# A change to a kernel

A Trainium2 kernel in Tile. Each change is traced through the code before it is run; then its result is given, and at the end why.

## The inputs

From the reference program:

~~~python
D_MODEL = 1024
BATCH = 1
SEQ = 1024
DEPTH = 1
MEM_LEN = 256
M_HEADS = 4
M_DQK = 128
M_DV = 256
CHUNK = 128
CONV_K = 4
D_HEADS = 8
D_HD = 64
D_DV = 2 * D_HD
Q_BLOCK = 128
C_HEADS = 4
C_DQK = 128
C_DV = 256
D_FF = 4 * D_MODEL
N_BRANCH = 3
EPS = 1e-6
M_QK_W = M_HEADS * M_DQK
M_V_W = M_HEADS * M_DV
D_Q_W = D_HEADS * 2 * D_HD
D_V_W = D_HEADS * D_DV
C_Q_W = C_HEADS * C_DQK
C_V_W = C_HEADS * C_DV
IN_SPLIT_SIZES = (M_QK_W, M_QK_W, M_V_W, M_HEADS, M_HEADS, M_V_W, D_Q_W, D_Q_W, D_V_W, C_Q_W)
IN_COLS = sum(IN_SPLIT_SIZES)
kernel_name = 'hybrid_mlstm_diffattn_memxattn_block'
_drawn_inputs = setup_inputs
def setup_inputs(seed: int = 0) -> dict:
    key = jax.random.key(seed)
    ks = iter(jax.random.split(key, 40))
    def nrm(shape, scale):
        return scale * jax.random.normal(next(ks), shape, jnp.float32)
    def gain(shape):
        return 1.0 + nrm(shape, 0.02)
    L = DEPTH
    return {
        'x': nrm((BATCH, SEQ, D_MODEL), 1.0),
        'mem': nrm((BATCH, MEM_LEN, D_MODEL), 1.0),
        'norm_mix_g': gain((L, D_MODEL)),
        'w_in': nrm((L, D_MODEL, IN_COLS), D_MODEL ** -0.5),
        'b_igate': nrm((L, M_HEADS), 0.1),
        'b_fgate': jnp.linspace(3.0, 6.0, M_HEADS, dtype=jnp.float32)[None, :] + nrm((L, M_HEADS), 0.1),
        'conv_w': nrm((L, CONV_K, 2 * M_QK_W), CONV_K ** -0.5),
        'conv_b': nrm((L, 2 * M_QK_W), 0.02),
        'm_norm_g': gain((L, M_V_W)),
        'dq_norm_g': gain((L, D_HD)),
        'dk_norm_g': gain((L, D_HD)),
        'lam_q1': nrm((L, D_HD), 0.1),
        'lam_k1': nrm((L, D_HD), 0.1),
        'lam_q2': nrm((L, D_HD), 0.1),
        'lam_k2': nrm((L, D_HD), 0.1),
        'subln_g': gain((L, D_DV)),
        'cq_norm_g': gain((L, C_DQK)),
        'ck_norm_g': gain((L, C_DQK)),
        'mem_norm_g': gain((L, D_MODEL)),
        'w_mem_kv': nrm((L, D_MODEL, C_Q_W + C_V_W), D_MODEL ** -0.5),
        'w_gate': nrm((L, D_MODEL, N_BRANCH * D_MODEL), D_MODEL ** -0.5),
        'b_gate': nrm((L, N_BRANCH * D_MODEL), 0.02),
        'w_proj_m': nrm((L, M_V_W, D_MODEL), M_V_W ** -0.5),
        'w_proj_d': nrm((L, D_V_W, D_MODEL), D_V_W ** -0.5),
        'w_proj_c': nrm((L, C_V_W, D_MODEL), C_V_W ** -0.5),
        'w_out': nrm((L, D_MODEL, D_MODEL), D_MODEL ** -0.5),
        'norm_mlp_g': gain((L, D_MODEL)),
        'w_up': nrm((L, D_MODEL, D_FF), D_MODEL ** -0.5),
        'w_down': nrm((L, D_FF, D_MODEL), D_FF ** -0.5),
    }
def setup_inputs(seed=0):
    import zlib
    import numpy as np
    out = dict(_drawn_inputs(seed))
    spreads = {}
    factors = {'norm_mix_g': 2.979,
     'b_igate': 64.0,
     'conv_b': 61.391,
     'm_norm_g': 46.861,
     'dq_norm_g': 6.212,
     'dk_norm_g': 6.11,
     'lam_k2': 3.673,
     'subln_g': 34.201,
     'cq_norm_g': 8.0,
     'ck_norm_g': 8.0,
     'mem_norm_g': 8.0,
     'b_gate': 8.0,
     'norm_mlp_g': 8.98}
    for name, (base, spread) in spreads.items():
        noise = np.random.default_rng([zlib.crc32(name.encode()), seed]).standard_normal(out[name].shape)
        drawn = base * np.exp(spread * noise) if base else spread * noise
        out[name] = __import__('jax').numpy.asarray(drawn.astype(out[name].dtype))
    for name, factor in factors.items():
        out[name] = (out[name] * factor).astype(out[name].dtype)
    return out
~~~

## The kernel

This version passes the check below. Parts that the changes do not touch are left out, as marked.

~~~python
import math
from contextlib import ExitStack, contextmanager
import numpy as np
import concourse.bass as bass
import concourse.tile as tile
from concourse import mybir
from concourse.masks import make_identity
F32 = mybir.dt.float32
F32R = mybir.dt.float32r
AF = mybir.ActivationFunctionType
ALU = mybir.AluOpType
AX = mybir.AxisListType
PSUM = bass.MemoryType.PSUM
P = 128
D = 1024
S = 1024
NT = 8
NK = 8
EPS = 1e-6
NEG = -1.0e30
# ... lines 21 to 27 stand in the diff
    def __init__(self, enter, name):
        self.pools = [enter(name=f"{name}{i}", bufs=1, space=PSUM) for i in range(8)]
    def tile(self, shape, dt, tag, name):
        return self.pools[int(tag[-1])].tile(shape, dt, tag=tag, name=name)
def line(pool, shape, dt, tag, name):
    if len(shape) > 2 or shape[1] % 32 == 0:
        return pool.tile(shape, dt, tag=tag, name=name)
    return pool.tile([shape[0], -(-shape[1] // 32) * 32], dt, tag=tag, name=name)[:, 0 : shape[1]]
class Ring:
    def __init__(self, pools):
        self.pools, self.i = pools, -1
    def tile(self, *a, **k):
        self.i += 1
        return self.pools[self.i % len(self.pools)].tile(*a, **k)
class InOrder:
    def __init__(self, tc, eng):
        self.tc, self.eng = tc, eng
    def __getattr__(self, n):
        f = getattr(self.eng, n)
        def g(*a, **k):
            return self.tc.keep_in_program_order(f(*a, **k))
        return g
class Layer:
    def __init__(self, tc, a, out):
        self.tc, self.nc, self.a, self.out = tc, tc.nc, a, out
        self.V, self.A, self.S = tc.nc.vector, tc.nc.scalar, tc.nc.sync
        self.gw, self.graw, self.gate_n, self.gdone = [], {}, 0, 0
        self.n = 0
    def name(self, s):
        self.n += 1
        return f"{s}_{self.n}"
    pinned, defer = False, None
    nmm, kmm = 0, 2
    def pin(self, ins):
        if self.pinned:
            self.tc.keep_in_program_order(ins)
    def mm(self, out, l, r, start, stop):
        self.pin(self.nc.tensor.matmul(out, l, r, start=start, stop=stop))
    def transpose(self, out, x):
        self.pin(self.nc.tensor.transpose(out, x, self.ident))
    def other_tile(self):
        return self.pmm.tile([P, 512], F32, tag=f"mm{1 - self.nmm}", name=self.name("pr"))
    def po_tile(self):
        return self.ptp.tile([P, 512], F32, tag="tp", name=self.name("po"))
    def split2(self, hi, lo, src):
        self.A.copy(hi, src)
        low = lambda: self.V.tensor_sub(lo, src, f32(hi))
        if self.defer is None:
            low()
        else:
            self.defer.append(low)
    def split(self, hi, lo, src, scale=None):
        nc = self.nc
        if scale is None:
            nc.scalar.copy(hi, src)
            nc.vector.tensor_sub(lo, src, f32(hi))
        else:
            nc.scalar.activation(hi, src, AF.Copy, scale=scale)
            nc.vector.scalar_tensor_tensor(out=lo, in0=src, scalar=scale, in1=f32(hi), op0=ALU.mult, op1=ALU.subtract)
    def mm3(self, out, l, r, first, last):
        mm = self.mm
        mm(out, l[0], r[0], start=first, stop=False)
        mm(out, l[0], r[1], start=False, stop=False)
        mm(out, l[1], r[0], start=False, stop=last)
    @contextmanager
    def rings(self, *spec):
        with ExitStack() as c:
            yield [
                Ring([c.enter_context(self.tc.tile_pool(name=f"{n}{i}", bufs=1)) for i in range(k)]) for n, k in spec
            ]
    def rsqrt_mean(self, r, ss, width, n):
        g = self.nc.gpsimd
        g.tensor_scalar(r, ss, 1.0 / width, EPS, op0=ALU.mult, op1=ALU.add)
        g.tensor_tensor(out=r, in0=r, in1=self.mhalf[:, 0:n], op=ALU.pow)
    def load_w(self, src, n, kper):
        nc = self.nc
        nk = src.shape[1]
        out = []
        for k0 in range(0, nk, kper):
            raw = self.rp.tile([P, kper * n], F32, tag="raw", name=self.name("raw"))
# ... lines 108 to 117 left out
        return self.ptp.tile([P, 512], F32, tag="tp", name=self.name("tp"))
# ... lines 119 to 143 left out
    def consts(self, tmp):
# ... lines 145 to 149 left out
        raw = tmp.tile([P, P], F32, name="vraw")
# ... lines 151 to 160 left out
        self.dv = cp.tile([P, 40], F32, name="dv")
        d = self.dv
# ... lines 163 to 181 left out
            r = self.rp.tile([P, kper * n], F32, tag="raw", name=self.name("raw"))
# ... lines 183 to 202 left out
    def phase_x(self, kv, tmp):
# ... lines 204 to 351 left out
        d = self.dv
# ... lines 353 to 367 left out
    def branch_c(self, pool, room):
# ... lines 369 to 374 left out
        def stream():
# ... lines 376 to 391 left out
            for _ in range(32):
                next(self.gates)
# ... lines 394 to 411 left out
            V.scalar_tensor_tensor(out=mx[:, 4:8], in0=mx[:, 0:4], scalar=-1.0, in1=r4, op0=ALU.mult, op1=ALU.mult)
            pr[t] = [sc, mx]
        def exps(t):
            sc, mx = pr[t]
            r4 = Q[t][1]
            pe = pool.tile([P, D], F32, tag="cpe", name=self.name("cpe"))
            for h in range(4):
                s = slice(h * 256, (h + 1) * 256)
                A.activation(
                    pe[:, s], sc[:, s], AF.Exp, bias=mx[:, 4 + h : 5 + h], scale=r4[:, h : h + 1],
                    accum_out=mx[:, 8 + h : 9 + h],
                )
            pr[t] = [pe, mx]
        def probs(t):
            pe, mx = pr[t]
            V.reciprocal(mx[:, 8:12], mx[:, 8:12])
            p4 = pe.rearrange("p (h m) -> p h m", h=4)
            e = V if t == NT - 1 else nc.gpsimd
            e.tensor_mul(p4, p4, mx[:, 8:12].unsqueeze(2).broadcast_to([P, 4, 256]))
        def ptr(hf, h, j):
            pt = self.tp_tile()
            for i in range(4):
                c = h * 256 + j * P
                self.transpose(pt[:, i * P : (i + 1) * P], pr[hf * 4 + i][0][:, c : c + P])
            t = pool.tile([P, 2, 512], F32R, tag="cpT", name=self.name("cpT"))
            self.split2(t[:, 0], t[:, 1], pt)
            pT[hf, h, j] = t
        def values(hf, h):
            sc = self.sc_tile()
            for v in range(2):
                c = h * 256 + v * P
                for j in range(2):
                    self.mm3(
                        sc[:, v * 512 : v * 512 + 512], (self.mv[:, j, 0, c : c + P], self.mv[:, j, 1, c : c + P]),
                        (pT[hf, h, j][:, 0], pT[hf, h, j][:, 1]), j == 0, j == 1,
                    )
            for v in range(2):
                y = pool.tile([P, 512], F32, tag="y", name=self.name("yc"))
                if v == 0 and hf:
                    A.copy(y, sc[:, 0:512])
                else:
                    V.tensor_copy(y, sc[:, v * 512 : v * 512 + 512])
                self.store_y(2, h * 2 + v, hf, y)
        items = []
        add = lambda p, f, *x: items.append((p, lambda: f(*x)))
        for t in range(NT):
            b = 8 * t + 17 - 2 * (t == 7)
            add(b, scores, t)
            add(8 * t + 12, turn, t)
            add(b + 4 - (t == 7), exps, t)
            add(b + 9 - (t == 7), probs, t)
        for k in range(NK):
            add(41 + 2 * k + k // 2, self.gate_load)
        self.wqk, self.wv = {}, {}
        def begin():
            room()
            self.early = self.pieces(self.wv, 3, self.a["wmv3"], 264, 4)
        add(72, begin)
        for p in (78, 80, 82, 84, 86, 88, 90, 92):
            add(p, lambda: next(self.early))
        b4 = ((58, 64), (66, 69), (70, 74), (75, 79)), ((84, 87), (87, 90), (90, 93), (93, 96))
        for hf in range(2):
            for h in range(4):
                b, c = b4[hf][h]
                add(b, ptr, hf, h, 0)
                add(b + 1, ptr, hf, h, 1)
                add(c, values, hf, h)
        self.weave(stream(), items)
        self.pinned = False
        self.S, self.V, self.A = nc.sync, nc.vector, nc.scalar
    def gate_fetch(self, n):
        if n < NG * NK and n not in self.graw:
            g, k = divmod(n, NK)
            r = self.grp.tile([P, 512], F32, tag="raw", name=self.name("raw"))
            self.S.dma_start(r.rearrange("p (k n) -> p k n", k=2), self.a["wgate"][g][:, k : k + 2, :])
            self.graw[n], self.graw[n + 1] = r[:, 0:256], r[:, 256:512]
    def gate_load(self):
        n = self.gate_n
        if n == NG * NK:
# ... lines 491 to 497 stand in the diff
        self.gw.append((t[:, 0], t[:, 1]))
        self.gate_n = n + 1
    def gate_steps(self, runs):
        nc = self.nc
        g = 0
        for run in runs:
            for r in range(run):
                while self.gate_n < (g + 1) * NK:
                    self.gate_load()
                w = self.gw[g * NK : g * NK + NK]
                for q in range(4):
                    m, hf = divmod(q, 2)
                    ft = g * 2 + m
                    s = slice(hf * 512, (hf + 1) * 512)
                    c = slice(m * P, (m + 1) * P)
                    ps = self.mm_tile()
                    for k in range(NK):
                        self.mm3(ps, (w[k][0][:, c], w[k][1][:, c]), (self.hT[:, k, 0, s], self.hT[:, k, 1, s]), k == 0, k == NK - 1)
                        at = (3, 7, 11, 15, 19, 23, 26, 30)
                        if r < run - 1 and q * NK + k in at and self.gate_n < (g + 2) * NK:
                            self.gate_load()
                        self.gdone = (g * 4 + q) * NK + k + 1
                        if k < NK - 1:
                            yield
                    t = self.gpool.tile([P, 512], F32, tag="gt", name=self.name("gt"))
                    self.A.activation(t, ps, AF.Tanh, bias=self.bg[:, ft : ft + 1], scale=0.5)
                    (self.A if g == NG - 2 else nc.sync).dma_start(self.gdr[ft, :, s], t)
                    yield
                g += 1
    def weave(self, stream, items):
        items = sorted(items, key=lambda i: i[0])
        pos = 0
        for _ in stream:
            pos += 1
            while items and items[0][0] <= pos:
                items.pop(0)[1]()
        for _, f in items:
            f()
    def m_gates(self, pool, gi, gf, ps):
        nc = self.nc
        V = nc.vector
        W = 32
        def tl(n):
            return pool.tile([W, P], F32, name=n)
        self.transpose(ps[0:W, 0:P], gi)
        self.transpose(ps[0:W, P : 2 * P], gf)
        i_, f_ = ps[0:W, 0:P], ps[0:W, P : 2 * P]
        e, u, w, s, b, aa, ca = (tl(n) for n in ("g_e", "g_u", "g_w", "g_s", "g_b", "g_a", "g_c"))
        g, z = ca, e
        nc.scalar.activation(e, f_, AF.Abs)
        nc.scalar.activation(e, e, AF.Exp, scale=-1.0)
        V.tensor_scalar_add(u, e, 2.0)
        V.reciprocal(u, u)
        V.tensor_mul(u, u, e)
        V.tensor_mul(w, u, u)
        V.tensor_scalar(s, w, 1.0 / 15, 1.0 / 13, op0=ALU.mult, op1=ALU.add)
        yield
        for c in (11, 9, 7, 5, 3, 1):
            V.tensor_mul(s, s, w)
            V.tensor_scalar_add(s, s, 1.0 / c)
        V.scalar_tensor_tensor(out=s, in0=s, scalar=2.0, in1=u, op0=ALU.mult, op1=ALU.mult)
        V.scalar_tensor_tensor(out=s, in0=f_, scalar=0.0, in1=s, op0=ALU.min, op1=ALU.subtract)
        V.memset(z, 0.0)
        yield
        V.tensor_tensor_scan(b, s, z, 0.0, op0=ALU.add, op1=ALU.add)
        V.tensor_sub(aa, i_, b)
        V.tensor_tensor_scan(ca, aa, aa, NEG, op0=ALU.max, op1=ALU.max)
        two = pool.tile([W, 2], F32, name="g_two")
        V.tensor_copy(two[:, 0:1], ca[:, P - 1 : P])
        V.tensor_copy(two[:, 1:2], b[:, P - 1 : P])
        dr = nc.dram_tensor("g_dr", (W, 2), F32).ap()
        nc.sync.dma_start(dr, two)
        am = pool.tile([4, 8, 2], F32, name="g_am")
        nc.sync.dma_start(am, dr.rearrange("(t h) c -> h t c", h=4))
        yield
        am2 = pool.tile([4, 2, 8], F32, name="g_am2")
        V.tensor_copy(am2[:, 0], am[:, :, 0])
        V.tensor_copy(am2[:, 1], am[:, :, 1])
        m = pool.tile([4, 9], F32, name="g_m")
# ... lines 577 to 625 left out
    def m_first(self, gp, sxp, wop, evp, pbk):
# ... lines 627 to 642 left out
        units = [(self.gdr, 2 * g, a["wgq"][g - NG]) for g in range(NG, 12)]
# ... lines 644 to 684 left out
        gt = sxp[3].tile([P, 8, 2, 256], F32R, tag="sx", name=self.name("gws"))
        class GW:
            i = -1
            def tile(_, *x, **k):
                _.i += 1
                return gt[:, _.i]
# ... lines 691 to 730 left out
        for _ in range(32):
            next(self.gates)
# ... lines 733 to 798 left out
    def branch_m(self, pool, tail):
# ... lines 800 to 812 left out
                raw = self.rp.tile([P, 512], F32, tag="raw", name=self.name("raw"))
# ... lines 814 to 996 left out
        filler = self.gates
# ... lines 998 to 1054 left out
        raw = {}
        def load(hd, k):
            r = self.rp.tile([P, 768], F32, tag="raw", name=self.name("raw"))
# ... lines 1058 to 1073 left out
    def d_gemm(self, pool, kv):
        nc = self.nc
        V, A = self.V, self.A
        self.after, self.prep = [], []
        kls = [pool.tile([P, 2, 512], F32R, tag=f"dkl{i}", name=f"dkl{i}") for i in range(4)]
# ... lines 1079 to 1081 left out
        def turns(rw, rr, vh, j, rest):
            qT = pool.tile([P, 2, 512], F32R, tag="dq", name=self.name("dq"))
            kd = pool.tile([P, 2, 512], F32R, tag="dk", name=self.name("dk"))
# ... lines 1085 to 1115 left out
        def evict(ps, i, rw, vh, rr, j):
            v = pool.tile([P, 2, P], F32R, tag="dv", name=self.name("dv"))
            self.split2(v[:, 0], v[:, 1], ps[:, 256:384])
            A.copy(rw[:, i], ps[:, 0:256].rearrange("p (a d) -> p a d", a=4))
            scr = pool.tile([P, 256], F32, tag="dscr", name=self.name("dscr"))
# ... lines 1121 to 1131 left out
        for j in range(16):
            hd, hf = divmod(j, 2)
            w = self.dw[hd]
            rr = pool.tile([P, 64], F32, tag="drr", name=self.name("drr"))[:, 0:16].rearrange("p (a b) -> p a b", a=4)
            rw = pool.tile([P, 4, 4, 64], F32, tag="draw", name=self.name("draw"))
# ... lines 1137 to 1146 left out
    def branch_d(self, pool, dw):
# ... lines 1148 to 1152 left out
        gates = self.gates
        NS = 64
        def fill(n):
            for _ in range(n):
                if next(gemm, None) is None and self.gdone < (NG - 1) * 32:
                    next(gates)
# ... lines 1159 to 1172 left out
        def scores(s, c):
# ... lines 1174 to 1177 left out
            if c == 0:
                info[s] = [
                    [pool.tile([P, D], F32, tag=f"dpe{q}", name=self.name("dpe")) for q in range(2)],
                    pool.tile([P, 64], F32, tag="dst", name=self.name("dst"))[:, 0:8],
# ... lines 1182 to 1214 left out
        def turn(s, h2):
            hf, i = divmod(s % 8, 4)
            nb = 4 if h2 < hf else i + 1
            pt = self.tp_tile()
            for j in range(nb):
                c0 = (h2 * 4 + j) * P
                self.transpose(pt[:, j * P : (j + 1) * P], info[s][0][0][:, c0 : c0 + P])
            aT = pool.tile([P, 2, 512], F32R, tag="daT", name=self.name("daT"))
            info[s].append(aT)
            n = nb * P
            return (
                lambda: A.copy(aT[:, 0, 0:n], pt[:, 0:n]),
                lambda: V.tensor_sub(aT[:, 1, 0:n], pt[:, 0:n], f32(aT[:, 0, 0:n])),
            )
        def values(s):
            hd, i8 = divmod(s, 8)
            hf, i = divmod(i8, 4)
            t8 = info[s][1]
            po = self.po_tile()
            first = True
            for h2 in range(hf + 1):
                nb = 4 if h2 < hf else i + 1
                aT = info[s][2 + h2]
                v = kv[hd * 2 + h2][3]
                for j in range(nb):
                    s_ = slice(j * P, (j + 1) * P)
                    last = h2 == hf and j == nb - 1
                    self.mm(po[:, 0:256], aT[:, 0, s_], v[j].rearrange("p a d -> p (a d)"), start=first, stop=False)
                    self.mm(po[:, 0:128], aT[:, 1, s_], v[j][:, 0], start=False, stop=last)
                    first = False
            if i == 0:
                oS[s // 4] = pool.tile([P, 4, P], F32, tag="doS", name=self.name("doS"))
            o = oS[s // 4]
            A.activation(o[:, i], po[:, 0:128], AF.Copy, scale=t8[:, 6:7])
            V.scalar_tensor_tensor(
                out=o[:, i], in0=po[:, 128:256], scalar=t8[:, 6:7], in1=o[:, i], op0=ALU.mult, op1=ALU.add
            )
        def norm(hh, part):
            o = oS[hh]
            if part == 0:
                scr = pool.tile([P, 512], F32, tag="dscr2", name=self.name("dscr2"))
                A.activation(scr, o.rearrange("p a d -> p (a d)"), AF.Square)
                sums[hh] = scr
            if part == 1:
                so = pool.tile([P, 4], F32, tag="dso", name=self.name("dso"))
                V.tensor_reduce(so, sums[hh].rearrange("p (a d) -> p a d", a=4), axis=AX.X, op=ALU.add)
                self.rsqrt_mean(so, so, 128, 4)
                sums[hh] = so
            if part == 2:
                V.tensor_mul(o, o, sums[hh].unsqueeze(2).broadcast_to([P, 4, P]))
            if part == 3:
                pt = self.tp_tile()
                for i in range(4):
                    self.transpose(pt[:, i * P : (i + 1) * P], o[:, i])
                y = pool.tile([P, 512], F32, tag="y", name=self.name("yd"))
                A.activation(y, pt, AF.Copy, scale=self.gsub)
                self.store_y(1, hh // 2, hh % 2, y, A if hh == 15 else nc.sync)
        self.after, self.prep = [], []
        for n in range(8):
            p = self.prep.pop(0) if self.prep else None
            fill(1)
            if p:
                p[0]()
            fill(2)
            if p:
                p[1]()
            after()
            fill(3)
            ahead(n)
            if p:
                p[2]()
            fill(2)
        for s in range(NS + 5):
            hh, i = divmod(s - 2, 4)
            more = s < NS
            if more:
                scores(s, 0)()
            p = self.prep.pop(0) if self.prep else None
            if 1 <= s <= NS:
                combine(s - 1)
            if p:
# ... lines 1296 to 1308 stand in the diff
                exp = scores(s, 1)
            self.defer = []
            if 1 <= s <= NS:
                hi, lo = turn(s - 1, 0)
                hi()
                ahead(s)
                if more:
                    exp()
                if s % 8 != 6:
                    fill(1)
                lo()
                lows()
                if (s - 1) % 8 >= 4:
                    hi, lo = turn(s - 1, 1)
                    hi()
                    lo()
            else:
                ahead(s)
                if more:
                    exp()
                fill(1)
                lows()
            if p:
                p[2]()
            if hh >= 1 and i < 2 and s <= NS:
                norm(hh - 1, 1 + i)
            fill(1)
            if 2 <= s < NS + 2 and i == 3:
                norm(hh, 0)
        assert self.gdone == (NG - 1) * 32 and len(kv) == 16
        self.pinned = False
        self.V, self.A = nc.vector, nc.scalar
    PROD = ((0, 0), (1, 2), (4, 4), (5, 5), (2, 6), (3, 3), (6, 1))
    PASSES = (
        (0, (0, 1)), (1, (0, 1)), (2, (0, 1, 2)), (3, (0, 1, 2, 3)),
        (0, (2, 3, 4)), (1, (2, 3, 4, 5)), (2, (3, 4, 5, 6)), (3, (4, 5, 6, 7)),
        (0, (5, 6, 7, 8)), (1, (6, 7, 8, 9)), (2, (7, 8, 9, 10)), (3, (8, 9, 10, 11)),
        (0, (9, 10, 11, 12)), (1, (10, 11, 12, 13)), (2, (11, 12, 13, 14)),
        (0, (13, 14, 15)), (1, (14, 15)), (2, (15,)), (3, (12, 13, 14, 15)),
    )
    def mlp(self, sp, ssq, E):
        tc, nc, a = self.tc, self.nc, self.a
        V0, S0, A0, G0 = nc.vector, nc.sync, nc.scalar, nc.gpsimd
        V, S, A, G = (InOrder(tc, e) for e in (V0, S0, A0, G0))
        half = lambda d, f, hf: d[f, :, hf * 512 : (hf + 1) * 512]
        one_ = lambda n: E(name=n, bufs=1)
        gl0, gl1, xo2, xo3, ev, wop1, xo0, xo1, xtp, xrp, wr0, wr1, wr2, acc0, wop2, wop3, wr3, one, top = (
            one_(n)
            for n in (
                "gl0", "gl1", "xo2", "xo3", "ev", "wop1", "xo0", "xo1", "xtp", "xrp", "wr0", "wr1", "wr2", "acc0",
                "wop2", "wop3", "wr3", "tone", "top",
            )
        )
        gl = gl0, gl1
        rb = one.tile([P, D], F32, tag="rb2", name="rb2")
        slots = (xo0, xo1, xo2, xo3)
        wrp, wop = Ring([wr0, wr1, wr2, wr3]), Ring([wop1, wop2, wop3])
        self.pinned = True
        mv = self.mm
        ups = [(0, (0, 1)), (1, (0, 1, 2, 3)), (0, (2, 3))] + [(u, (0, 1, 2, 3)) for u in range(2, 16)]
        srcs = [a["wup"][u][:, kp] for u, kps in ups for kp in kps]
        nup = len(srcs)
        srcs += [a["wdown"][g][:, q] for g, qs in self.PASSES for q in qs]
        raws, W = [], []
        def raw(S=S):
            n = len(raws)
            if n < len(srcs):
                r = wrp.tile([P, 8, P], F32, tag="wraw", name=self.name("wraw"))
                S.dma_start(r[:, 0:4], srcs[n])
                raws.append(r)
        def wsum(n, G=G):
            if n < len(srcs):
                r = raws[n]
                G.tensor_add(r[:, 4], r[:, 0], r[:, 3])
                G.tensor_sub(r[:, 5], r[:, 4], r[:, 1])
                G.tensor_sub(r[:, 6], r[:, 1], r[:, 0])
                G.tensor_sub(r[:, 7], r[:, 2], r[:, 5])
        def wsp(A=A, V=V):
            m = len(W)
# ... lines 1388 to 1707 left out
    def projections(self, wr, ws, xr, a0, a1):
# ... lines 1709 to 1799 left out
        for n, _ in enumerate(self.gates, 1):
# ... lines 1801 to 1806 left out
        x2.slot = a3
# ... lines 1808 to 1813 left out
        gt = {}
        def gate(b, u, i):
# ... lines 1816 to 1818 left out
            gt[b, u, i] = t
        def gates(b, u):
# ... lines 1821 to 1840 left out
        def merge_c(u, e):
            for i in (1, 3, 2, 0):
                STT(mg[4 * u + i], gt.pop((2, u, i)), e[:, i])
        def merge_d(u, e):
            for i in (1, 3, 2, 0):
                t = gt[1, u, i]
# ... lines 1847 to 1851 left out
        def parts(u):
            for i in (1, 3, 2, 0):
                f = 4 * u + i
                mg[f] = mgp.tile([P, 512], F32R, tag="ml", name=self.name("ml"))
                split(hi[f], mg[f], gt.pop((1, u, i)))
        def unit(b, n, merge):
# ... lines 1858 to 1869 left out
            more = lambda: gates(b, u + 1) if u < 3 else None
# ... lines 1871 to 1884 left out
        gates(2, 0)
# ... lines 1886 to 1906 left out
        slots = [(hf, g, m) for hf in range(2) for g in range(4) for m in range(2)]
# ... lines 1908 to 1914 left out
        def merge_m(n, ps):
            hf, g, m = slots[n]
            i = 2 * m + hf
            t = gt.pop((0, g, i))
# ... lines 1919 to 1965 left out
        gates(1, 0)
# ... lines 1967 to 2000 left out
    def tail(self, rows, one, co, ci):
# ... lines 2002 to 2016 left out
        gts = [one(c1, f"gt{i}") for i in range(4)]
# ... lines 2018 to 2028 left out
            w0, hi, mg = rows.send({f: mhp.tile([P, 512], F32R, name=f"mh{f}") for f in range(8, 16)})
            wr, ws = self.out_pools
            self.rp = Tag(wr, "wraw")
            self.wp = Tag([ws[2], ev, ws[0], ws[1]], "w")
            op = Tag(op, "op")
            for g in range(4):
                def res(m, hf, ps):
                    f = g * 2 + m
                    s = slice(hf * 512, (hf + 1) * 512)
                    x = fetch(a["xT"], f, hf)
                    V.scalar_tensor_tensor(out=x, in0=ps, scalar=0.5, in1=x, op0=ALU.mult, op1=ALU.add)
                    nc.sync.dma_start(half(self.x1d, f, hf), x)
                    if f == 0:
                        nc.scalar.activation(ssq[:, s], x, AF.Square)
                    else:
                        q = op.tile([P, 512], F32, tag="sq", name=self.name("sq"))
                        nc.scalar.activation(q, x, AF.Square)
                        G.tensor_add(ssq[:, s], ssq[:, s], q)
                    h = op.tile([P, 512], F32, tag="h2", name=self.name("h2"))
                    nc.scalar.activation(h, x, AF.Copy, scale=self.vec[:, R_MLP + f : R_MLP + f + 1])
                    nc.sync.dma_start(half(self.h2d, f, hf), h)
                w = w0 if g == 0 else self.load_w(a["wout"][g], 256, 4)
                self.group(w, lambda k, i, hf: mg[2 * k + hf] if i else hi[2 * k + hf], res, g == 0)
        c1.close()
        co.close()
        self.pw = Banks(lambda *x, **k: c9.enter_context(tc.tile_pool(*x, **k)), "pw")
        self.mlp(sp, ssq, lambda *x, **k: c9.enter_context(tc.tile_pool(*x, **k)))
        c9.close()
        c0.close()
    def run(self):
        tc, nc = self.tc, self.nc
        with ExitStack() as ctx:
            E = lambda *x, **k: ctx.enter_context(tc.tile_pool(*x, **k))
            self.cp = E(name="consts", bufs=1)
            E(name="edge", bufs=1, side="right").tile([P, 24], F32, name="edge")
            with tc.tile_pool(name="ctmp", bufs=1) as ctmp, tc.tile_pool(name="ptc", bufs=1, space=PSUM) as self.ptp:
                self.consts(ctmp)
            c = self.cp
            self.one0 = c.tile([P, 2], F32, name="one0")
            self.zero2 = c.tile([P, 2], F32, name="zero2")
            nc.vector.memset(self.one0[:, 0:1], 1.0)
            nc.vector.memset(self.one0[:, 1:2], 0.0)
            nc.vector.memset(self.zero2, 0.0)
            self.tmaskT = c.tile([P, P], F32, name="tmaskT")
            nc.gpsimd.memset(self.tmaskT, 0.0)
            nc.gpsimd.affine_select(
                out=self.tmaskT, in_=self.tmaskT, pattern=[[1, P]], compare_op=ALU.is_ge, fill=NEG, base=0,
                channel_multiplier=-1,
            )
            dt = lambda n, s: nc.dram_tensor(n, s, F32).ap()
            self.yd = [dt("y0", (8, P, D))] + [dt(f"y{b}", (4, P, 7, 512)) for b in (1, 2)]
            self.gdr = dt("gates", (24, P, D))
            self.thd = dt("tho_d", (8, P, D))
            self.x1d = dt("x1_d", (8, P, D))
            self.h2d = dt("h2_d", (8, P, D))
            self.rd = dt("r_d", (16, P, 7, 512))
            with ExitStack() as c1:
                E1 = lambda *x, **k: c1.enter_context(tc.tile_pool(*x, **k))
                self.pmm = E1(name="pmm", bufs=1, space=PSUM)
                self.ptp = E1(name="ptp", bufs=2, space=PSUM)
                sct = ExitStack()
                self.psc = sct.enter_context(tc.tile_pool(name="psc", bufs=2, space=PSUM))
                hp = E1(name="hp", bufs=1)
                self.hT = hp.tile([P, NK, 2, S], F32R, name="hT")
                with ExitStack() as c2:
                    E2 = lambda *x, **k: c2.enter_context(tc.tile_pool(*x, **k))
                    kv = E2(name="kv", bufs=1)
                    cr = ExitStack()
                    self.wp = cr.enter_context(tc.tile_pool(name="wp", bufs=4, side="right"))
                    self.rp = cr.enter_context(tc.tile_pool(name="rp", bufs=5, side="right"))
                    cw, cq = ExitStack(), ExitStack()
                    def room():
                        cr.close()
                        R = lambda c, n, k: Ring([c.enter_context(tc.tile_pool(name=f"{n}{i}", bufs=1, side="right")) for i in range(k)])
                        self.wp = R(cw, "wpa", 8)
                        self.wrp = R(cq, "wrm", 4)
                    with tc.tile_pool(name="ptmp", bufs=1) as tmp0, tc.tile_pool(name="ptmp2", bufs=2) as tmp, tc.tile_pool(name="ptmp8", bufs=8) as tmp8:
                        class T:
                            def tile(_, shape, dt, tag, name):
# ... lines 2108 to 2114 stand in the diff
                                p = {"cpe": pc4, "cpT": pc3, "cscr": pc1, "gt": pc1, "cqT": pc1}.get(tag, pc)
                                return line(p, shape, dt, tag, name)
                        self.gpool = T2()
                        self.branch_c(T2(), room)
                with ExitStack() as c3:
                    E3 = lambda *x, **k: c3.enter_context(tc.tile_pool(*x, **k))
                    R3 = lambda n, k, **kk: Ring([E3(name=f"{n}{i}", bufs=1, **kk) for i in range(k)])
                    c3.push(cw)
                    gm = E3(name="gm", bufs=1)
                    with ExitStack() as c4:
                        E4 = lambda *x, **k: c4.enter_context(tc.tile_pool(*x, **k))
                        R4 = lambda n, k, **kk: Ring([E4(name=f"{n}{i}", bufs=1, **kk) for i in range(k)])
                        c4.push(cq)
                        sxp = [E4(name=f"sxp{i}", bufs=1) for i in range(4)]
                        wop, evp = R4("wom", 3), R4("evm", 2)
                        sct.close()
                        pbk = E4(name="pbk", bufs=1, space=PSUM)
                        self.m_first(gm, sxp, wop, evp, pbk)
                    self.psc = E1(name="psc2", bufs=2, space=PSUM)
                    self.rp = R3("rpm", 6, side="right")
                    self.wp.pools += R3("wpb", 20).pools[::-1]
                    self.wp.i = 7
                    pm1, pm, pm3, pm2 = (E3(name=n, bufs=b) for n, b in (("pm1", 1), ("pm", 2), ("pm3", 3), ("pm2", 2)))
                    class T3:
                        def tile(_, shape, dt, tag, name):
                            p = pm3 if tag == "pre" else pm2 if tag == "tho" else pm if tag in ("gt", "ngb", "wib", "cv", "Ch", "C", "hss", "den") else pm1
                            return line(p, shape, dt, tag, name)
                    self.gpool, self.gwp, self.grp = T3(), self.wp, self.rp
                    self.branch_m(T3(), 1)
                cw, cr = ExitStack(), ExitStack()
                self.wp, self.rp, ptm = (
                    Ring([c.enter_context(tc.tile_pool(name=f"{n}{i}", bufs=1)) for i in range(k)])
                    for c, n, k in ((cw, "wpg", 14), (cr, "rpg", 2), (cr, "ptm", 1))
                )
                if True:
                    dw = self.d_weights()
                    with tc.tile_pool(name="pg", bufs=2) as self.gpool, tc.tile_pool(name="pys", bufs=2) as pys, ExitStack() as c5:
                        self.gwp = Ring([c5.enter_context(tc.tile_pool(name=f"wpq{i}", bufs=1, side="right")) for i in range(8)])
                        self.grp = Ring([c5.enter_context(tc.tile_pool(name=f"rpq{i}", bufs=1, side="right")) for i in range(2)])
                        for n in range(32):
                            next(self.gates)
                            if n in (3, 7, 11, 15, 19, 23, 26, 30):
                                next(dw)
                            if n in (0, 8):
                                t = pys.tile([P, 8, 512], F32, tag="pys", name=f"pys{n}")
                                nc.sync.dma_start(t[:, 0:4], self.yd[2][2 + n // 8][:, 0:4])
                                self.block_sums(nc.vector, t[:, 0:3], t[:, 3:7])
                                nc.sync.dma_start(self.yd[2][2 + n // 8][:, 3:7], t[:, 3:7])
                    self.gwp, self.grp = self.wp, self.rp
                    with tc.tile_pool(name="pd", bufs=2) as pd, tc.tile_pool(name="pd3", bufs=3) as pd3, tc.tile_pool(name="pdm", bufs=1) as pdm, tc.tile_pool(name="pd5", bufs=2) as pd5, tc.tile_pool(name="pdv", bufs=5) as pdv, tc.tile_pool(name="pdv2", bufs=17) as pdv2, tc.tile_pool(name="pd4", bufs=4) as pd4:
                        self.tmask = ptm.tile([P, D], F32, name="tmask")
                        nc.gpsimd.memset(self.tmask, 0.0)
                        nc.gpsimd.affine_select(
                            out=self.tmask[:, D - P : D], in_=self.tmask[:, D - P : D], pattern=[[-1, P]],
                            compare_op=ALU.is_ge, fill=NEG, base=0, channel_multiplier=1,
                        )
                        class T4:
                            def tile(_, shape, dt, tag, name):
                                tag = "dscr2" if tag == "gt" else tag
                                p = pd5 if tag == "draw" else pdv if tag == "drr" else pdv2 if tag == "dv" else pd4 if tag == "dk" else pdm if tag.startswith("dkl") else pdm if tag == "dpe1" else pd3 if tag in ("daT", "dst") else pdm if tag in ("dscr", "dscr2") else pd
                                return line(p, shape, dt, tag, name)
                        self.gpool = T4()
                        self.branch_d(T4(), dw)
                    cr.close()
                    co, ci, cl = ExitStack(), ExitStack(), ExitStack()
                    one = lambda c, n, **k: c.enter_context(tc.tile_pool(name=n, bufs=1, reuse_waits="tile", **k))
                    wr = [one(co, f"pwr{i}", side="right") for i in range(3)]
                    ws = [one(co, f"pws{i}", side="right") for i in (2, 1, 0)]
                    xr = one(co, "pxr", side="right")
                    a0, a1 = ([one(ci, f"pa{i}{j}", side="right") for j in range(2)] for i in range(2))
                    ws = ws[::-1]
                    self.out_pools = wr, ws
                    rows = self.projections(wr, ws, xr, a0, a1)
                    with tc.tile_pool(name="pgh", bufs=2, side="right", reuse_waits="tile") as self.gpool:
                        next(rows)
                    cw.close()
            self.tail(rows, one, co, ci)
_IN_SHAPES = {}
def pack(i):
    w_in = i["w_in"][0]
    def grp(w, cols):
        return np.ascontiguousarray(w[:, cols].reshape(-1, P, len(cols)).transpose(1, 0, 2))
    r = lambda a, n: list(range(a, a + n))
    w = {}
    w["x"] = i["x"][0]
    w["xT"] = i["x"][0].T.reshape(8, P, S)
    w["mem"] = i["mem"][0]
    kv = i["w_mem_kv"][0]
    w["wkv"] = np.stack([grp(kv, r(g * 512, 512)) for g in range(3)])
    w["wcq"] = grp(w_in, r(6152, 512))
    w["wmv3"] = grp(w_in, r(1792, 264))
    w["wmv"] = np.stack([grp(w_in, r(1024 + 256 * h, 256)) for h in range(3)])
    w["wmqk"] = np.stack([grp(w_in, r(128 * h, 128) + r(512 + 128 * h, 128)) for h in range(4)])
    w["wd"] = np.stack([grp(w_in, r(3080 + 128 * h, 128) + r(4104 + 128 * h, 128) + r(5128 + 128 * h, 128)) for h in range(8)])
    def quads(m):
        k, n = m.shape
        q = m.reshape(k // 256, 2, P, n // 256, 2, P)
        q = np.stack([q[:, 0, :, :, 1], q[:, 0, :, :, 0], q[:, 1, :, :, 0], q[:, 1, :, :, 1]], 0)
        return q.transpose(3, 2, 1, 0, 4)
    wg = i["w_gate"][0]
    w["wgate"] = np.stack([grp(wg, r(256 * g, 256)) for g in range(NG)])
    w["wgq"] = quads(wg[:, 256 * NG :])
    w["wmo"] = quads(w_in[:, 2056:3080])
    for n, s in (("wpm", "w_proj_m"), ("wout", "w_out")):
        w[n] = np.stack([grp(i[s][0], r(256 * g, 256)) for g in range(4)])
    w["wpd"], w["wpc"] = quads(i["w_proj_d"][0]), quads(i["w_proj_c"][0])
    w["wup"] = quads(i["w_up"][0])
    w["wdown"] = quads(i["w_down"][0])
    w["vecs"] = np.concatenate(
        [
            i["norm_mix_g"][0].reshape(8, P), i["mem_norm_g"][0].reshape(8, P), i["norm_mlp_g"][0].reshape(8, P),
            i["m_norm_g"][0].reshape(8, P), i["conv_b"][0].reshape(8, P), i["conv_w"][0].reshape(32, P),
            i["b_gate"][0].reshape(24, P), i["subln_g"], i["cq_norm_g"], i["ck_norm_g"],
            np.concatenate([i["dq_norm_g"], i["dq_norm_g"]], 1), np.concatenate([i["dk_norm_g"], i["dk_norm_g"]], 1),
        ]
    )
    w["lamv"] = np.concatenate([i["lam_q1"][0], i["lam_k1"][0], i["lam_q2"][0], i["lam_k2"][0]])
    w["gbias"] = np.concatenate([i["b_igate"][0], i["b_fgate"][0]])
    return w
def kernel(**inputs):
    import concourse.bacc as bacc
    from concourse.bass_utils import run_bass_kernel_spmd
    w = pack({k: np.asarray(v) for k, v in inputs.items()})
    nc = bacc.Bacc("TRN2", target_bir_lowering=False, num_devices=1, dynamic_dma_scratch_size=1024)
    arrays, args = {}, {}
    for k, v in w.items():
        v = np.ascontiguousarray(v)
        arrays[f"in_{k}"] = v
        args[k] = nc.dram_tensor(f"in_{k}", v.shape, mybir.dt.from_np(v.dtype), kind="ExternalInput").ap()
    out = nc.dram_tensor("out_0", (NK, P, S), F32, kind="ExternalOutput").ap()
    with tile.TileContext(nc) as tc:
        Layer(tc, args, out).run()
    r = run_bass_kernel_spmd(nc, [arrays], core_ids=[0])
    return np.ascontiguousarray(r.results[0]["out_0"].reshape(D, S).T).reshape(1, S, D)
~~~

## The check

Each version is built for the chip and then run in the instruction-level simulator with its race detector on. The run must end, and the outputs must be finite and agree with the reference within bounds. A version can fail by a data race, a semaphore race, a deadlock, NaN or inf, wrong values, a read of memory that it has not written, or a refusal by the build. The simulator fills memory that was never written with NaN and refuses most reads of bytes that still belong to an earlier tile. Tile gives a tile its slot at its first write; tiles of one tag take their slots in the order in which the code first writes them, while other ready work may be reordered; a deadlock over slots is found when the kernel is built. The race detector takes semaphore waits and drains, with what follows from them, as order. Queue order serves between TensorE's matmuls and transposes, except in the row-tile case below; on another engine it does not order a compute instruction's write after an earlier compute instruction's read, whatever the distance. It also counts as data races, when nothing orders them, two engines on one PSUM bank and 32-partition quadrant, reads included; two matmuls from different row tiles of one tiling mode into one bank and quadrant; and two Pool instructions in which different Q7 cores both read or both write the same 16 partitions, the cores being counted from each operand's start partition. A wait on an engine's compute instruction covers its earlier compute instructions. Most reads of SBUF or PSUM bytes last written under another tensor's name are refused, padding included.

## Change 1, to the kernel above

~~~diff
--- before.py
+++ after.py
@@ -21,7 +21,7 @@
 LAM_INIT = 0.8 - 0.6 * math.exp(-0.3 * 0)
 R_MIX, R_MEM, R_MLP, R_MN, R_CB, R_CW, R_BG = 0, 8, 16, 24, 32, 40, 72
 R_SUB, R_CQ, R_CK, R_DQ, R_DK, R_END = 96, 97, 98, 99, 100, 101
-NG = 9
+NG = 8
 def f32(ap):
     return ap.bitcast(F32)
 class Banks:
@@ -491,7 +491,7 @@
             return
         if n % 2 == 0:
             self.gate_fetch(n)
-            if (n + 2) % NK or (n + 2) // NK not in (1, 2, 3, 4, 5, 8):
+            if (n + 2) % NK or (n + 2) // NK not in (1, 2, 3, 4, 5):
                 self.gate_fetch(n + 2)
         t = self.gwp.tile([P, 2, 256], F32R, tag="w", name=self.name("w"))
         self.split2(t[:, 0], t[:, 1], self.graw.pop(n))
@@ -1296,13 +1296,13 @@
                 p[0]()
             if hh >= 1 and i < 2 and s > NS:
                 norm(hh - 1, 1 + i)
-            fill(4 if s > 1 else 3)
+            fill(2 if s >= NS - 8 else 4 if s > 1 else 3)
             if 2 <= s < NS + 2:
                 values(s - 2)
             if p:
                 p[1]()
             after()
-            fill(3 if s < 2 or s % 8 == 6 else 2)
+            fill(1 if s >= NS - 8 else 3 if s < 2 or s % 8 == 6 else 2)
             if hh >= 1 and i == 2:
                 norm(hh - 1, 3)
             if more:
@@ -2108,7 +2108,7 @@
                                 p = tmp8 if tag in ("xk", "r1") else tmp if tag in ("mx", "sq", "r4", "kr", "rm") else tmp0
                                 return line(p, shape, dt, tag, name)
                         self.phase_x(kv, T())
-                    self.gates = self.gate_steps((1, 1, 1, 1, 1, 4))
+                    self.gates = self.gate_steps((1, 1, 1, 1, 1, 3))
                     with tc.tile_pool(name="rpc", bufs=2) as self.grp, tc.tile_pool(name="pc", bufs=2) as pc, tc.tile_pool(name="pc1", bufs=1) as pc1, tc.tile_pool(name="pc3", bufs=3) as pc3, tc.tile_pool(name="pc4", bufs=8) as pc4, tc.tile_pool(name="wpc", bufs=8) as self.gwp:
                         class T2:
                             def tile(_, shape, dt, tag, name):
~~~

### Trace

1. Hunks in order.
   - `NG` goes from 9 to 8. It alters `units` in `m_first`, the `wgate`/`wgq` packing, the `(NG - 1) * 32` cap and assert, and the `g == NG - 2` store queue.
   - `gate_load` drops 8 from the groups that are not prefetched.
   - `branch_d` changes its fills for s >= 56: 4 becomes 2, and 2 or 3 becomes 1.
   - `gate_steps` runs become (1,1,1,1,1,3).

2. Packing. `wgate` has 8 groups. `wgq = quads(wg[:, 2048:])` is 1024 wide, so it has 4 groups, and `range(8, 12)` indexes 0..3. The shapes agree. The body that consumes the fourth unit is left out.

3. Prefetch and weight ring. Each group takes 32 `next` calls. Going by the excluded group starts 1 to 5, group 4 runs in the `pg` block. `branch_d` then runs groups 5 and 6, and group 7 is left for `projections`. Raw 56 is fetched at n=54, into the two `rpg` pools. Do the 14 `wpg` slots suffice? Group 5 takes eight slots and group 6 tiles 0..5 take six. Tile 6 loads at index 26 onto the slot of group 5 tile 0, last read at index 24. Tile 7 loads at 30, after the read at 25. Group 7 repeats this pattern, so the ring holds.

4. Does the assert hold? The old fills are 8 per s (4+2+1+1, at s%8==6 4+3+0+1, at s<2 3+3+1+1), and the prologue gives 8*8 = 64. Through s=55 that makes 64+56*8 = 512 steps, which fits 16 j of 32 GEMM steps. The body of `d_gemm` is partly left out, so 512 is an inference. The new fills from s=56 give 5 each, and 4 at s=62: 12*5+4 = 64. 160+64 = 224 = 7*32. The assert holds exactly, and any longer GEMM would break it.

5. Deferred lows. The load of n=63 falls at index 30 of group 6, which is step 63, in the `fill(1)` of the else branch at s=68. `lows()` follows it before the next step. Group 6 stores go through `self.A` and group 7 through `nc.sync`, the same roles as before.

6. Where do gate evictions land now? `t = self.gpool.tile(..., tag="gt")` is renamed by `T4` to `dscr2`, in `pdm` with bufs=1. `norm(hh, 0)` writes its `scr` into the same tag, and `norm(hh, 1)` reads it with `V.tensor_reduce`. No `gt` tile may therefore be first written between those two calls if the engines are held to program order and the reduce waits, directly or through other engines, behind that write.
   - Old: evictions come at gate steps 8, 16, ..., the last `fill(1)` of each s. That is after `norm(.., 1)` and before `norm(.., 0)`, so the window is always clear.
   - New: steps by s are 56: 1-5, 57: 6-10, 58: 11-15, 59: 16-20, 60: 21-25, 61: 26-30, 62: 31-34, 63: 35-39, 64: 40-44, 65: 45-49.

7. Windows. `norm(.., 0)` runs at the end of s=57, 61 and 65. `norm(.., 1)` runs late in s=58 and s=62, and early in s=66. At s=58 the window covers steps 11-14, with no multiple of 8. At s=66 it holds no fill. At s=62 it covers 31-33 and holds step 32, the second step of `fill(2 ...)`, which is group 5's q=3, k=7 eviction.

8. Following s=62. `norm(14, 0)` at s=61 put `scr` in the only `dscr2` slot. The step 32 `self.A.activation(t, ps, AF.Tanh, ...)` needs that slot. Its release needs the `V.tensor_reduce` of `norm(14, 1)`, written later in s=62. Between them stands `values(60)`: `A.activation(o[:, i], po...)`, then `V.scalar_tensor_tensor(... in1=o[:, i] ...)`. In program order, VectorE reaches the reduce only after that op, which waits for the ScalarE write to `o`, which sits behind the Tanh, which waits for the reduce. The cycle closes.

9. Could the scheduler lift the reduce ahead? Only if VectorE or ScalarE is unpinned. The assignment of `self.V` and `self.A` is in left-out lines, but `branch_d` ends with `self.pinned = False` and `self.V, self.A = nc.vector, nc.scalar`, a reset that has a purpose only if they were `InOrder` wrappers. Pinned so, an instruction that waits for its slot holds the pinned ones after it on its engine.

10. Weighing. Shapes, counts, the weight ring and the assert close. The single `dscr2` slot is taken by a gate tile at s=62 while its previous tile still awaits a reader behind it. That is a cycle on any schedule keeping program order, and it would be found when slots are assigned in the build. The forecast is a deadlock. The remaining doubt is the unseen pinning and the GEMM step count.

Verdict before the run: it deadlocks (chance of passing: 12 in 100).

### Result

The version deadlocked.

~~~text
DeadlockException: Deadlock detected!
Tile raw_1963_12703 (needed by I-12704, InstDMACopy from kernel.py::486) is waiting for a slot of tag 'raw' of pool 'rpg0' (bufs=1); all of that tag's slots are held by raw_1917_12443.
Tile gt_1931_12514 (needed by I-12515, InstActivation from kernel.py::48) is waiting for a slot of tag 'dscr2' of pool 'pdm' (bufs=1); all of that tag's slots are held by dscr2_1925_12489.
Tile raw_1971_12764 (needed by I-12765, InstDMACopy from kernel.py::486) is waiting for a slot of tag 'raw' of pool 'rpg1' (bufs=1); all of that tag's slots are held by raw_1945_12584.
Tile tp_1938_12551 (needed by I-12552, InstMatmult from kernel.py::67) is waiting for a slot of tag 'tp' of pool 'ptp' (bufs=2); all of that tag's slots are held by po_1932_12517, tp_1936_12542.
If the tiles on a line above must be live at the same time, raise bufs= for their tag or give some of them another tag.
  line 2245, in kernel: with tile.TileContext(nc) as tc:
~~~

## Trying a fix

Steps 7 and 8: gt_1931_12514 is the step 32 Tanh output, and dscr2_1925_12489, the scratch of norm(14, 0), fills pdm's one slot. The raw and tp waits likely follow. Step 32 must leave that window without cutting the 64 steps; the s = 61 fill leaves earlier steps alone.

~~~diff
--- before.py
+++ after.py
@@ -1297,5 +1297,5 @@
             if hh >= 1 and i < 2 and s > NS:
                 norm(hh - 1, 1 + i)
-            fill(2 if s >= NS - 8 else 4 if s > 1 else 3)
+            fill(4 if s == NS - 3 else 2 if s >= NS - 8 else 4 if s > 1 else 3)
             if 2 <= s < NS + 2:
                 values(s - 2)
~~~

Step 32 becomes the last fill of s=61, before norm(14, 0), as in the passing version. Later evictions 40, 48, 56 and 64 fall in s=63, early 65, late 66 and 68, outside all windows. The capacity is 66 steps and the gdone cap stops at 224, so the assert holds. Risks: left-out preparation code, the load timing after s=61, or a fault in m_first's fourth unit or projections that the build had not reached. Chance of passing: 77 in 100.

The patched version passed the check.

The run confirms that a gate eviction at the end of s=61 and none at s=62 before the reduce leaves an order that the build accepts; the patched version was not run on a chip. The patch cures the fault. It gives up the smaller first fill at s=61 only. A second slot for `dscr2` would be another place to mend, untried and at a cost in SBUF.

## Why change 1 failed

Two things decide the case: the check's stated rule that tiles of one tag are first written in code order, and the program order that pinned instructions keep on their engine. A pinned write may therefore not need a one-slot tag while the holder's last reader waits, directly or through other engines, behind that write. Before the change, eight gate steps per s put each eviction in the last `fill(1)`, after `norm(.., 1)` and before `norm(.., 0)`.

On a chip. The build stops while the instructions are being ordered, so no program exists and nothing reaches a chip.

The trace in hindsight. The forecast was right. Steps 6 to 8 decided it, and they hold.

Step 4 took 512 GEMM steps from a body partly left out. The message places the waiting Tanh just before the tiles of `values`, as the count has it. Step 9 inferred the in-order wrappers from the reset at the end of `branch_d`. The message confirms it for ScalarE: it places the waiting `InstActivation` at kernel.py::48, which by count is the `return self.tc.keep_in_program_order(...)` of `InOrder`. For VectorE the stalled build supports it without printing the lines. Step 3 placed groups by inference and judged the weight ring without the left-out code that fills it, and step 2 left the fourth unit's consumer unseen. The patched version keeps the groups, the ring and that unit, and meets no fault there. It runs two gate steps more at s=61, so the later steps fall at other points than step 6 lists.

To carry over. When a change shifts how many generator steps run between fixed calls, recount where each tile of a shared tag is first written, and check that, where all of the tag's slots are held, the last reader whose release would free one does not wait, directly or through other engines, behind the pinned instruction that needs the slot.
